# A change to a kernel

A Trainium2 kernel in raw Bass. Each change is traced through the code before it is run; then its result is given, and at the end why.

## The inputs

From the reference program:

~~~python
D_MODEL = 2048
BATCH = 1
SEQ = 128
DEPTH = 2
DEC_BATCH = 1
DEC_SEQ = 128
PAST_LEN = 128
GRID_W = 64
D_MIX = D_MODEL
HEAD_DIM = 128
N_HEADS = (D_MIX // 2) // HEAD_DIM
N_KV_HEADS = 2
GROUP = N_HEADS // N_KV_HEADS
D_ATTN = N_HEADS * HEAD_DIM
D_KV = N_KV_HEADS * HEAD_DIM
ROPE_THETA = 10000.0
Q_BLOCK = 128
D_CONV = D_MIX // 4
CONV_WIDTH = 3
D_RWKV = D_MIX // 4
RWKV_HEAD = 64
RWKV_HEADS = D_RWKV // RWKV_HEAD
DECAY_RANK = 32
A_RANK = 32
GATE_RANK = 96
D_RWKV_IN = 3 * D_RWKV + DECAY_RANK + A_RANK + GATE_RANK
D_IN = D_ATTN + 2 * D_KV + 3 * D_CONV + D_RWKV_IN
SPLIT_IN = [D_ATTN, D_ATTN + D_KV, D_ATTN + 2 * D_KV, D_ATTN + 2 * D_KV + D_CONV,
            D_ATTN + 2 * D_KV + 2 * D_CONV, D_ATTN + 2 * D_KV + 3 * D_CONV]
SPLIT_RWKV = [D_RWKV, 2 * D_RWKV, 3 * D_RWKV, 3 * D_RWKV + DECAY_RANK,
              3 * D_RWKV + DECAY_RANK + A_RANK]
D_FF = -(-(8 * D_MODEL) // (3 * 256)) * 256
N_MOD = 6
EPS = 1e-6
GN_EPS = 64e-5
def setup_inputs(seed: int = 0) -> dict:
    key = jax.random.key(seed)
    ks = jax.random.split(key, 32)
    def nrm(i, shape, scale):
        return jax.random.normal(ks[i], shape, jnp.float32) * scale
    L, D = DEPTH, D_MODEL
    return {
        'x_prompt': nrm(0, (BATCH, SEQ, D), 1.0),
        'x_sample': nrm(1, (DEC_BATCH, DEC_SEQ, D), 1.0),
        'cache_k': nrm(2, (DEC_BATCH, L, PAST_LEN, N_KV_HEADS, HEAD_DIM), 1.0),
        'cache_v': nrm(3, (DEC_BATCH, L, PAST_LEN, N_KV_HEADS, HEAD_DIM), 1.0),
        'state_rwkv': nrm(4, (DEC_BATCH, L, 2, RWKV_HEADS, RWKV_HEAD, RWKV_HEAD), 0.1),
        'c': nrm(5, (DEC_BATCH, D), 1.0),
        'c_ctx': nrm(6, (D,), 1.0),
        'w_ada': nrm(7, (L, D, N_MOD * D), D ** -0.5),
        'b_ada': nrm(8, (L, N_MOD * D), 0.01),
        'norm_g': 1.0 + nrm(9, (L, 4, D), 0.05),
        'w_in': nrm(10, (L, D, D_IN), D ** -0.5),
        'q_norm': 1.0 + nrm(11, (L, HEAD_DIM), 0.05),
        'k_norm': 1.0 + nrm(12, (L, HEAD_DIM), 0.05),
        'conv_w': nrm(13, (L, CONV_WIDTH, D_CONV), CONV_WIDTH ** -0.5),
        'rwkv_mu': 0.5 + nrm(14, (L, D_RWKV_IN), 0.1),
        'rwkv_w0': nrm(15, (L, 2, D_RWKV), 1.0),
        'rwkv_w_up': nrm(16, (L, 2, DECAY_RANK, D_RWKV), 0.1),
        'rwkv_a0': nrm(17, (L, 2, D_RWKV), 0.1),
        'rwkv_a_up': nrm(18, (L, 2, A_RANK, D_RWKV), 0.1),
        'rwkv_g_up': nrm(19, (L, GATE_RANK, D_RWKV), GATE_RANK ** -0.5),
        'rwkv_k_k': 0.85 + nrm(20, (L, D_RWKV), 0.02),
        'rwkv_k_a': 1.0 + nrm(21, (L, D_RWKV), 0.02),
        'rwkv_r_k': nrm(22, (L, RWKV_HEADS, RWKV_HEAD), 0.1),
        'rwkv_ln_g': 1.0 + nrm(23, (L, D_RWKV), 0.05),
        'rwkv_ln_b': nrm(24, (L, D_RWKV), 0.01),
        'w_out': nrm(25, (L, D_MIX, D), D_MIX ** -0.5),
        'w_gate': nrm(26, (L, D, D_FF), D ** -0.5),
        'w_up': nrm(27, (L, D, D_FF), D ** -0.5),
        'w_down': nrm(28, (L, D_FF, D), D_FF ** -0.5),
    }
def setup_inputs(seed=0):
    import zlib
    import numpy as np
    out = dict(_drawn_inputs(seed))
    spreads = {}
    factors = {'state_rwkv': 8.0, 'q_norm': 8.0, 'rwkv_ln_g': 6.694, 'rwkv_ln_b': 54.455}
    for name, (base, spread) in spreads.items():
        noise = np.random.default_rng([zlib.crc32(name.encode()), seed]).standard_normal(out[name].shape)
        drawn = base * np.exp(spread * noise) if base else spread * noise
        out[name] = __import__('jax').numpy.asarray(drawn.astype(out[name].dtype))
    for name, factor in factors.items():
        out[name] = (out[name] * factor).astype(out[name].dtype)
    return out
~~~

## The kernel

This version passes the check below. Parts that the changes do not touch are left out, as marked.

~~~python
from contextlib import ExitStack
import numpy as np
import concourse.bass as bass
from concourse import mybir
F32 = mybir.dt.float32
F32R = mybir.dt.float32r
U32 = mybir.dt.uint32
ALU = mybir.AluOpType
ACT = mybir.ActivationFunctionType
AX = mybir.AxisListType.X
P = 128
LAYERS = 2
D = 2048
KT = D // P
NW = 512
HD = 128
# ... lines 17 to 33 left out
LEVELS = 6
# ... lines 35 to 46 left out
Q_LAYER = Q_FFN + FF_TILES * 6
C_ID, C_BO, C_BM, C_LV = 0, 128, 256, 384
C_I2 = C_LV + LEVELS * HALF
# ... lines 50 to 66 left out
def constants():
# ... lines 68 to 73 left out
    for n in range(LEVELS):
        both = same(1 << n) - same(2 << n)
# ... lines 76 to 81 left out
    half = HD // 2
    inv = (np.float32(1.0) / (np.float32(10000.0) ** (np.arange(0, half, 2, dtype=np.float32) / np.float32(half))))
# ... lines 84 to 95 left out
def hybrid_trunk(nc, A, O):
    ctx = ExitStack()
    with ctx:
        def sb(name, shape, dt=F32, at=ctx):
            return at.enter_context(nc.sbuf_tensor(name, shape, dt))
# ... lines 101 to 126 left out
        bank = [ctx.enter_context(nc.psum_tensor(f"bank{i}", [P, NW], F32)) for i in range(8)]
# ... lines 128 to 134 left out
            rows1 = sb("rows1", [P, 2, NW], F32, ph)
            xs1 = sb("xs1", [P, 2, D], F32, ph)
            tf1 = sb("tf1", [P, 2, NW], F32, ph)
            csf = sb("csf", [P, 3, P], F32, ph)
        with ExitStack() as ph:
            qk = sb("qk", [P, 10, HD], F32, ph)
            scr = sb("scr", [P, 20, HD], F32, ph)
            qst = sb("qst", [P, 124], F32, ph)
            with ExitStack() as ph2:
                chT = sb("chT", [P, 2, 4, P], F32, ph2)
                mT = sb("mT", [P, 4, 2, 130], F32, ph2)
                cv = sb("cv", [P, 4, 2, P], F32, ph2)
            with ExitStack() as ph2:
                qT = sb("qT", [P, NH, P], F32, ph2)
                kT = sb("kT", [P, NKV, 256], F32, ph2)
                pr = sb("pr", [P, NH, 256], F32, ph2)
                proj = sb("proj", [P, 2, D_IN], F32, ph2)
        with ExitStack() as ph:
            uT = sb("uT", [P, 14, 2, 130], F32, ph)
            with ExitStack() as ph2:
                tmp3 = sb("tmp3", [P, 3, 2, P], F32, ph2)
                rkv = sb("rkv", [P, 3, 2, P], F32, ph2)
                kk = sb("kk", [P, 2, P], F32, ph2)
                ksq = sb("ksq", [P, 2, P], F32, ph2)
                nrm = sb("nrm", [P, 2, P], F32, ph2)
                xwa = sb("xwa", [64, 2, P], F32, ph2)
                xg = sb("xg", [GATE_RANK, 2, P], F32, ph2)
                wS = sb("wS", [64, 2, P], F32, ph2)
                gS = sb("gS", [GATE_RANK, P], F32, ph2)
                sa_ = sb("sigaa", [P, 4, 2, P], F32, ph2)
                gT = sb("gT", [P, 2, P], F32, ph2)
                cs = sb("cs", [P, 2, 2, 129], F32, ph2)
                E1 = sb("E1", [P, 2, 2, 129], F32, ph2)
                E2 = sb("E2", [P, 2, 2, 129], F32, ph2)
                amid = sb("amid", [P, 8], F32, ph2)
                kd = sb("kd", [P, 2, 2, P], F32, ph2)
                KR = sb("KR", [P, 2, 2, 2, P], F32, ph2)
                be = sb("be", [P, 2, 2, P], F32, ph2)
                ga = sb("ga", [P, 2, 2, P], F32, ph2)
                AE = sb("AE", [P, 2, 4, 256], F32, ph2)
# ... lines 175 to 181 stand in the diff
        with ExitStack() as ph:
            o = sb("o", [P, 2, D], F32, ph)
            with ExitStack() as ph2:
                xs2 = sb("xs2", [P, 2, D], F32, ph2)
                tf2 = sb("tf2", [P, 2, NW], F32, ph2)
            with ExitStack() as ph2:
                sg = sb("sg", [P, 2, NW], F32, ph2)
                ff = sb("ff", [P, 2, NW], F32, ph2)
                ffH = sb("ffH", [P, 4, 256], F32R, ph2)
                ffL = sb("ffL", [P, 4, 256], F32R, ph2)
        qc, qs = scr[:, 0:10], scr[:, 10:20]
        pT = scr[:, 0:16].rearrange("p (k h) t -> p k h t", k=2)
        sig = [sa_[:, d].rearrange("p g t -> p (g t)") for d in range(2)]
        aa = [sa_[:, 2 + d].rearrange("p g t -> p (g t)") for d in range(2)]
        yy = sig + aa
        bg0 = kd
        CT = tmp3[:].rearrange("p n g t -> p (n g t)")[:, 0:8 * HALF].rearrange("p (d s t) -> p d s t", d=2, s=4)
        U = ga[:].rearrange("p d g t -> p (d g t)").rearrange("p (d s t) -> p d s t", d=2, s=4)
        Rs = sa_[:, 2:4].rearrange("p d g t -> p (d g) t")
        SA = be[:].rearrange("p d g t -> p (d g) t")
        bgt = cs[:].rearrange("p d g t -> p (d g t)")[:, 0:4 * P].rearrange("p (d n j) -> p d n j", d=2, n=2)
        passed = sem("passed")
        con_in, c_in, x_in = sem("con_in"), sem("c_in"), sem("x_in")
        cs_done = sem("cs_done")
        raw_full = [sem(f"raw_full{n}") for n in range(SLOTS)]
        hi_ready, lo_ready = sem("hi_ready"), sem("lo_ready")
        chunk_used = sem("chunk_used")
        rows_out, ada_post = sem("rows_out"), sem("ada_post")
        evac_v, evac_s = sem("evac_v"), sem("evac_s")
        par_rows, par_tabs = sem("par_rows"), sem("par_tabs")
        prm_zero, cols_T = sem("prm_zero"), sem("cols_T")
        end_pe, end_act, end_dve, end_pool = sem("end_pe"), sem("end_act"), sem("end_dve"), sem("end_pool")
        vsteps, fsteps = sem("vsteps"), sem("fsteps")
        sq_in, ms_in, rs_in, xs_in = sem("sq_in"), sem("ms_in"), sem("rs_in"), sem("xs_in")
        nt_T, nt_f, nt_hi, nt_lo = sem("nt_T"), sem("nt_f"), sem("nt_hi"), sem("nt_lo")
        rg_m, rg_T = sem("rg_m"), sem("rg_T")
        rr_v, rp_T = sem("rr_v"), sem("rp_T")
        ac_v, rw_S1, rw_S1s, rw_W2, rw_R2 = (sem(n) for n in ("ac_v", "rw_S1", "rw_S1s", "rw_W2", "rw_R2"))
        cv_T, cv_ch, cv_z, cv_m, cv_out = sem("cv_T"), sem("cv_ch"), sem("cv_z"), sem("cv_m"), sem("cv_out")
        at_ms, at_rs, at_qk, at_T = sem("at_ms"), sem("at_rs"), sem("at_qk"), sem("at_T")
# ... lines 222 to 230 left out
        rw_bo, rw_bon, rw_bg, rw_bgT, rw_bgs = sem("rw_bo"), sem("rw_bon"), sem("rw_bg"), sem("rw_bgT"), sem("rw_bgs")
# ... lines 232 to 269 left out
        def dyn(ap, start, size):
            return ap[:, bass.ds(start, size)]
        block = ctx.enter_context(nc.Block())
        @block.sync
        def _(sp):
# ... lines 275 to 282 left out
            def load_tile(q, w, n0, width=NW):
                for c in range(CPT):
                    load(q, c, w[:, 2 * c:2 * c + 2, bass.ds(n0, width)], width)
            def load_down(q, w, j):
                for c in range(2 * OUT_TILES):
                    n0 = (c // 2) * NW
                    load(q, c, w[:, bass.ds(j * 4 + 2 * (c % 2), 2), n0:n0 + NW])
            with sp.Fori(0, LAYERS) as l:
# ... lines 291 to 293 left out
                with sp.Fori(0, 8) as i:
                    load_tile(ql + Q_ADA01 + i * 2, wada, i * NW)
                with sp.Fori(0, WIN_TILES - 1) as i:
                    load_tile(ql + Q_WIN + i * 2, win, i * NW)
                load_tile(ql + Q_WIN + (WIN_TILES - 1) * 2, win, (WIN_TILES - 1) * NW, WIN_LAST)
                with sp.Fori(0, 16) as i:
                    load_tile(ql + Q_ADA2 + i * 2, wada, i * NW + 2 * D)
                with sp.Fori(0, OUT_TILES) as i:
# ... lines 302 to 304 left out
                with sp.Fori(1, FF_TILES) as j:
# ... lines 306 to 311 left out
        def _(act):
            def hi(q, c0, c1, width=NW):
                for c in range(c0, c1):
# ... lines 315 to 318 left out
            def tile_done(q):
                act.wait_ge(chunk_used, q * 4 + (CPT + SLOTS))
            def evac(q, out, b, width=NW):
                tile_done(q)
# ... lines 323 to 418 left out
            def rwkv(l):
# ... lines 420 to 422 left out
                with act.Fori(0, FT) as f:
                    it = act.snap(l * FT + f)
                    qa = act.snap(l * Q_LAYER + Q_ADA2 + f * 8)
                    act.activation(wS[:], wla[:, :, bass.ds(f * P, P)], ACT.Copy)
                    act.activation(gS[:], wg[:, bass.ds(f * P, P)], ACT.Copy).then_inc(rw_stage, 1)
# ... lines 428 to 448 left out
                    part = bass.ds(f * 3, 3)
# ... lines 450 to 452 left out
                    def levels(n, q, first=False):
                        for w in range(2):
                            for d in range(2):
                                if w or not first:
                                    act.wait_ge(lv_U, n + (2 * w + d + 3))
                                    act.activation(U[:, d], bank[d][:, 0:4 * HALF].rearrange("p (s t) -> p s t", s=4),
                                                   ACT.Copy).then_inc(lv_Us, 1)
                            if w == 0 and first:
                                act.wait_ge(rw_bgT, it + 1)
                                act.activation(bgt, bank[7][:].rearrange("p (d n j) -> p d n j", d=2, n=2),
                                               ACT.Copy).then_inc(rw_bgs, 1)
                    levels(it * (2 * LEVELS), qa + 2, first=True)
                    with act.Fori(1, LEVELS // 2) as v:
                        levels(act.snap(it * (2 * LEVELS) + v * 4), act.snap(qa + 2 + v * 2))
                    for half, (done, said) in enumerate(((rw_S1, rw_S1s), (rw_SA, rw_SAs))):
                        act.wait_ge(done, it + 1)
                        for d in range(2):
                            hs = halves[d][half]
# ... lines 471 to 484 left out
                    act.activation(actH[:, bass.ds(f + 12, 1), :], yy[0].unsqueeze(1), ACT.Copy).then_inc(rw_hi, 1)
                    act.wait_ge(st_out, it * 32 + 32)
                    settle(act)
            def ffn(l):
                ql = l * Q_LAYER
                def gate(q, j):
                    tile_done(q)
# ... lines 492 to 501 left out
                with act.Fori(1, FF_TILES) as j:
                    qb = act.snap(ql + (Q_FFN - 2) + j * 6)
# ... lines 504 to 517 left out
            with act.Fori(0, LAYERS) as l:
                ql = act.snap(l * Q_LAYER)
# ... lines 520 to 576 left out
        def _(pool):
# ... lines 578 to 585 left out
            with pool.Fori(0, LAYERS) as l:
# ... lines 587 to 609 left out
                with pool.Fori(0, FT) as f:
                    it = pool.snap(l * FT + f)
                    for h in range(2):
                        hs = slice(RH * h, RH * h + RH)
                        e = pool.tensor_copy(s0bd[hs, :, hs], s0all[hs, :, bass.ds(f, 1), :].rearrange("p d f j -> p (d f) j"))
# ... lines 615 to 632 left out
                    pool.wait_ge(lv_C, it * (2 * LEVELS) + 2)
# ... lines 634 to 639 left out
                    with pool.Fori(1, LEVELS) as v:
                        n = pool.snap(it * (2 * LEVELS) + v * 2)
                        for d in range(2):
                            pool.wait_ge(lv_U, n + (d + 1))
                            settle(pool)
                            pool.tensor_tensor(CT[:, d], AC[:, d],
                                               con[:, bass.ds(v * HALF + C_LV, HALF)].unsqueeze(1).broadcast_to([P, 4, HALF]),
                                               ALU.mult).then_inc(lv_C, 1)
                    pool.wait_ge(lv_C, it * (2 * LEVELS) + 2 * LEVELS)
# ... lines 649 to 659 left out
        def _(pe):
# ... lines 661 to 679 left out
            def ada_chunks(q, c0, c1, b):
                for c in range(c0, c1):
                    pe.wait_ge(raw_full[c % SLOTS], q * 8 + 16 * (c // SLOTS + 1))
                    for n in range(2):
                        k = 2 * c + n
                        strip = 32 * (k % 4)
                        e = mm(bank[b][strip:strip + 32, :], csR[:, 2 * k:2 * k + 32], rawW[:, c % SLOTS, n], k < 4, k >= KT - 4)
                    e.then_inc(chunk_used, 1)
            def turn_rows(rows, b):
                for j in range(4):
                    e = mm(bank[b][:, 2 * j:2 * j + 2], rows[:, j * P:(j + 1) * P], con[:, C_SELT:C_SELT + 2])
                return e
            def ada(q, a):
                for t in range(2):
                    pe.wait_ge(rows_out, a + (t + 1))
                    ada_chunks(q + 2 * t, 0, CPT, 2 * t)
                for t in range(2):
                    pe.wait_ge(rows_out, a + (t + 3))
                    turn_rows(rows1[:, t], 4 + t).then_inc(ada_post, 1)
# ... lines 699 to 785 left out
                for g in range(2):
                    for f in range(4):
                        c = OFF_CONV + which * D_CONV + f * P
                        e = pe.transpose(bank[b0 + g][:, f * P:(f + 1) * P], proj[:, g, c:c + P], ident)
                    e.then_inc(cv_T, 1)
            def conv_in(l):
                evacuated(l, 5)
                conv_turn(l, 2, 4)
                pe.wait_ge(at_oa, l * 2 + 2)
                pe.wait_ge(at_ov, l * 2 + 2)
                conv_turn(l, 1, 6)
            def conv_gate(l):
                pe.wait_ge(cv_ch, l * 2 + 2)
                conv_turn(l, 0, 4)
            def turn_u(l, b):
                evacuated(l, 6 + b)
                for g in range(2):
                    if b == 0:
                        pe.wait_ge(cv_m, l * 2 + (g + 1))
                    elif b == 1:
                        pe.wait_ge(cv_out, l * 2 + (g + 1))
                    else:
                        pe.wait_ge((u_a, u_v)[g], l * 3 + 1)
                    for j in range(4):
                        c = OFF_RW + (4 * b + j) * P
                        e = pe.transpose(bank[(6, 4)[b % 2] + g][:, j * P:(j + 1) * P], proj[:, g, c:c + P], ident)
                    e.then_inc(u_T, 1)
            def turn_low(l):
                evacuated(l, 9)
                pe.wait_ge(u_a, l * 3 + 2)
                settle(pe)
                for g in range(2):
                    c = OFF_RW + 12 * P
                    pe.transpose(bank[4][0:64, g * P:(g + 1) * P], proj[:, g, c:c + 64], ident)
                    e = pe.transpose(bank[4][0:GATE_RANK, 256 + g * P:256 + (g + 1) * P], proj[:, g, c + 64:c + 160], ident)
                e.then_inc(u_T, 1)
            def rwkv(l):
                pe.wait_ge(lr_act, l + 1)
                settle(pe)
                with pe.Fori(0, FT) as f:
# ... lines 826 to 831 stand in the diff
                        mm(bank[2][:, d * 256:(d + 1) * 256], wS[32:64, d], flat(xwa[32:64]))
                    mm(bank[6][:, 0:256], gS[:], flat(xg[:])).then_inc(rw_lr, 1)
                    pe.wait_ge(rw_sq, it + 1)
                    mm(bank[0][:, 0:256], blk1, flat(ksq[:])).then_inc(rw_nrm, 1)
                    pe.wait_ge(rw_v, it + 1)
                    pe.wait_ge(rw_s0, it + 2)
                    for g in range(2):
                        pe.transpose(bank[3][:, g * P:(g + 1) * P], rkv[:, 2, g], ident)
# ... lines 840 to 847 stand in the diff
                            pe.wait_ge(rw_Vt, it + 1)
                            pe.wait_ge(rw_S0s, it + 1)
                        for m, left in enumerate((be, ga)):
                            if d == 1 and m == 1:
                                pe.wait_ge(rw_mA, it * 2 + 1)
                                settle(pe)
                            for g in range(2):
                                for h in range(2):
                                    hs = slice(RH * h, RH * h + RH)
# ... lines 857 to 863 stand in the diff
                            n = 2 * d + g
                            if g == 1:
                                mm(bank[6][:, n * P:(n + 1) * P], KR[:, d, g, 0], S0s[:, d], True, False)
                            for h in range(2):
                                e = mm(bank[6][:, n * P + h * RH:n * P + (h + 1) * RH], BF[:, d, 2 * g + h, 0:P],
                                       Vt[:, g, h * RH:(h + 1) * RH], g == 0, True)
# ... lines 870 to 879 stand in the diff
                                pe.wait_ge(lv_X, n + (2 * w + d + 1))
                                settle(pe)
                                for s in range(4):
                                    for hs in halves[0]:
                                        e = mm(bank[d][hs, s * HALF:(s + 1) * HALF], CT[hs, d, s], X[hs, d, s, 0:HALF])
                                e.then_inc(lv_U, 1)
                            if w == 1 and first:
                                pe.wait_ge(lv_X0, it + 1)
                            for d in range(2):
                                if w == 0 and first:
                                    continue
                                pe.wait_ge(lv_Us, m + (2 * w + d - 1))
                                settle(pe)
                                for s in range(4):
                                    for hs in halves[0]:
                                        out = bank[2 + d][hs, s * P:(s + 1) * P]
# ... lines 896 to 915 stand in the diff
                        pe.wait_ge(ready, it + 1)
                        settle(pe)
                        for g in range(2):
                            for h in range(2):
                                for d in range(2):
                                    n, hs = 2 * d + g, halves[d][half]
# ... lines 922 to 930 stand in the diff
                                for h in range(2):
                                    for d in range(2):
                                        n, (one, two) = 2 * d + g, halves[d]
# ... lines 934 to 939 stand in the diff
                            mm(bank[0][:, P:256], S0s[:, 0], KR[:, 0, 1, 1], True, False)
                            mm(bank[0][:, P:256], S0s[:, 1], KR[:, 1, 1, 1], False, False)
                        for h in range(2):
                            hs = slice(RH * h, RH * h + RH)
                            for d in range(2):
                                mm(bank[0][hs, g * P:(g + 1) * P], SA[:, 2 * d + g, hs], AE[:, d, 2 * g + h, P:256],
                                   g == 0 and d == 0, False)
                                e = mm(bank[0][hs, g * P:(g + 1) * P], Vt[:, g, hs], BF[:, d, 2 * g + h, P:256], False, d == 1)
                    e.then_inc(rw_Y, 1)
                    for d in range(2):
                        for h in range(2):
                            hs = slice(RH * h, RH * h + RH)
# ... lines 952 to 961 stand in the diff
                    pe.wait_ge(ff_u, l * FF_TILES + (j + 1))
                    for g in range(2):
                        for k in range(4):
                            e = pe.transpose(bank[4 + g][:, k * P:(k + 1) * P], ff[:, g, k * P:(k + 1) * P], ident)
                        e.then_inc(ff_T, 1)
                def down(s, j):
                    pe.wait_ge(ff_hi, l * (2 * FF_TILES) + (j * 2 + 2))
                    pe.wait_ge(ff_lo, l * (2 * FF_TILES) + (j * 2 + 2))
                    for n in range(4):
                        if n >= 2:
                            pe.wait_ge(dn_out, l * (4 * FF_TILES) + (j * 4 + (n + 3)))
                        for c in range(2):
                            i = 2 * n + c
                            pe.wait_ge(lo_ready, s * 4 + (i + 1))
                            for m in range(2):
                                k = 2 * c + m
                                for g in range(2):
                                    out = bank[(6 if n % 2 == 0 else 4) + g][:]
                                    Hk, Lk = ffH[:, k, g * P:(g + 1) * P], ffL[:, k, g * P:(g + 1) * P]
                                    mm(out, Hk, hiW[:, i % LEAD, m], k == 0, False)
                                    mm(out, Hk, loW[:, i % SLOTS, m], False, False)
                                    e = mm(out, Lk, hiW[:, i % LEAD, m], False, k == 3)
                            e.then_inc(chunk_used, 1)
                gemm(sl + S_FFN, (0, 1), normed=l * 16 + 8)
                gemm(sl + (S_FFN + 2), (2, 3))
                with pe.Fori(1, FF_TILES) as j:
                    sb_ = pe.snap(sl + (S_FFN - 2) + j * 6)
                    pe.wait_ge(ff_g, l * FF_TILES + j)
                    gemm(sb_, (0, 1))
                    pe.wait_ge(dn_out, l * (4 * FF_TILES) + j * 4)
                    turn(j - 1)
                    gemm(sb_ + 2, (2, 3))
                    down(sb_ + 4, j - 1)
                pe.wait_ge(dn_out, l * (4 * FF_TILES) + 4 * FF_TILES)
                turn(FF_TILES - 1)
                down(sl + (S_FFN + 4 + 6 * (FF_TILES - 1)), FF_TILES - 1)
            pe.sem_inc(chunk_used, SLOTS)
            pe.sem_inc(lv_U, 2)
            pe.wait_ge(con_in, 16)
# ... lines 1001 to 1003 left out
            with pe.Fori(0, LAYERS) as l:
                ql = pe.snap(l * Q_LAYER)
                with pe.Fori(0, 4) as i:
                    ada(pe.snap(ql + Q_ADA01 + i * 4), pe.snap(l * 8 + i * 2))
# ... lines 1008 to 1014 left out
                sl = pe.snap(l * S_LAYER)
# ... lines 1016 to 1058 left out
        def _(dve):
# ... lines 1060 to 1062 left out
            def lo(s, c0, c1, width=NW):
                for c in range(c0, c1):
# ... lines 1065 to 1068 left out
            def tile_done(q):
                dve.wait_ge(chunk_used, q * 4 + (CPT + SLOTS))
            def evac(q, out, b, width=NW):
                tile_done(q)
                dve.tensor_copy(out, bank[b][:, 0:width]).then_inc(evac_v, 1)
            mod = modT[:].rearrange("p m k g -> p (m k g)")
            def ada(q, i, a):
                for t in range(2):
                    qt = q + 2 * t
                    tile_done(qt)
                    dve.tensor_copy(rows1[:, t], bank[2 * t][:]).then_inc(rows_out, 1)
                for t in range(2):
                    dve.wait_ge(ada_post, a + (t + 1))
                    dve.tensor_copy(mod[:, bass.ds(i * 16 + 8 * t, 8)], bank[4 + t][:, 0:8])
# ... lines 1083 to 1217 left out
                    win(l, 54 + w, 55 + w)
                S.sync()
                for g in range(2):
                    dve.wait_ge(cv_T, l * 6 + (5 + g))
                    TT(mixF[:, 8:12, g * P:(g + 1) * P], cv[:, :, g], bank[4 + g][:].rearrange("p (f t) -> p f t", f=4),
                       ALU.mult).then_inc(cv_out, 1)
            def turn_u(l, b):
                dve.wait_ge(u_T, l * 7 + (2 * b + 2))
                dve.tensor_copy(uT[:, 4 * b:4 * b + 4, 1, 1:129],
                                bank[(6, 4)[b % 2] + 1][:].rearrange("p (f t) -> p f t", f=4)).then_inc(u_v, 1)
            def rwkv(l):
                lr = ((12, 64, xwa), (13, GATE_RANK, xg))
                for n, (k, w, out) in enumerate(lr):
                    S.mark(TT(tmp3[0:w, n], uT[0:w, k, :, 0:128], uT[0:w, k, :, 2:130], ALU.add))
                S.sync()
                for n, (k, w, out) in enumerate(lr):
                    S.mark(TS(tmp3[0:w, n], tmp3[0:w, n], muh[0:w, k:k + 1], None, ALU.mult))
                S.sync()
                for n, (k, w, out) in enumerate(lr):
                    e = STT(out[:], uT[0:w, k, :, 1:129], omu[0:w, k:k + 1], tmp3[0:w, n], ALU.mult, ALU.add)
                e.then_inc(lr_mix, 1)
                dve.wait_ge(lr_mix, l + 1)
                settle(dve)
                flat = lambda t: t.rearrange("p g t -> p (g t)")
                with dve.Fori(0, FT) as f:
                    it = dve.snap(l * FT + f)
                    qa = dve.snap(l * Q_LAYER + Q_ADA2 + f * 8)
                    R.start(it)
                    for n in range(3):
                        a = uT[:, bass.ds(f + 4 * n, 1)]
                        R.mark(TT(tmp3[:, n:n + 1], a[:, :, :, 0:128], a[:, :, :, 2:130], ALU.add))
                    R.sync()
                    for n in range(3):
                        R.mark(TS(tmp3[:, n], tmp3[:, n], dyn(muh, f + 4 * n, 1), None, ALU.mult))
                    R.sync()
                    for n in range(3):
                        a = uT[:, bass.ds(f + 4 * n, 1), :, 1:129].rearrange("p f g t -> p (f g) t")
                        e = STT(rkv[:, n], a, dyn(omu, f + 4 * n, 1), tmp3[:, n], ALU.mult, ALU.add)
                    e.then_inc(rw_v, 1)
                    dve.wait_ge(rw_v, it + 1)
# ... lines 1258 to 1263 stand in the diff
                        for g in range(2):
                            R.mark(dve.tensor_tensor_scan(cs[:, d, g, 1:129], ones, sig[d][:, g * P:(g + 1) * P], 0.0,
                                                          ALU.mult, ALU.add))
                    dve.wait_ge(rw_nrm, it + 1)
                    TS(flat(nrm[:]), bank[0][:, 0:256], KK_EPS, None, ALU.add).then_inc(rw_ns, 1)
                    R.sync()
                    mid = cs[:, :, :, 64:65].rearrange("p d g o -> p d (g o)")
                    TS(amid[:, 0:4].rearrange("p (d g) -> p d g", d=2), mid, ALPHA, None, ALU.mult)
                    TS(amid[:, 4:8].rearrange("p (d g) -> p d g", d=2), mid, -ALPHA, None, ALU.mult).then_inc(rw_c, 1)
                    dve.wait_ge(rw_aa, it + 1)
                    for d in range(2):
                        R.mark(TS(flat(kd[:, d]), aa[d], dyn(col, f + COL_KA, 1), dyn(oka, f, 1), ALU.mult, ALU.add))
                    R.mark(dve.tensor_copy(flat(gT[:]), bank[6][:, 0:256]))
                    R.sync()
                    for d in range(2):
                        R.mark(TT(kd[:, d], kd[:, d], k_, ALU.mult))
                    dve.wait_ge(rw_rs, it + 1)
                    R.step(dve.reciprocal(ksq[:], ksq[:]))
                    R.step(TT(kk[:], kk[:], ksq[:], ALU.mult))
                    for d in range(2):
                        R.mark(TT(flat(be[:, d]), flat(kk[:]), aa[d], ALU.mult))
                    R.sync()
                    dve.wait_ge(rw_E, it + 1)
                    for d in range(2):
                        Ei, Ex, Ev = ((E1[:, d, :, 1:129], E1[:, d, :, 0:128], E2[:, d, :, 1:129]) if d == 0 else
                                      (E2[:, d, :, 0:128], E2[:, d, :, 1:129], E1[:, d, :, 0:128]))
                        TT(KR[:, d, :, 0], kk[:], Ex, ALU.mult)
                        TT(KR[:, d, :, 1], r_, Ei, ALU.mult)
                        TT(ga[:, d], kd[:, d], Ev, ALU.mult)
                        TT(be[:, d], be[:, d], Ev, ALU.mult).then_inc(rw_kr, 1)
                    dve.wait_ge(rw_Vt, it + 1)
                    for d, mid in ((0, E2[:, 0, 1, 0:1]), (1, E1[:, 1, 1, 128:129])):
                        e = TS(S0s[:, d], bank[3][:, 256 + d * P:256 + (d + 1) * P], mid, None, ALU.mult)
                    e.then_inc(rw_S0s, 1)
                    for d in range(2):
                        dve.wait_ge(rw_A, it * 2 + (d + 1))
                        if d == 0:
                            dve.wait_ge(ab_z, l + 1)
                        mask = con[:, C_TRI + d * 256:C_TRI + (d + 1) * 256].bitcast(U32).unsqueeze(1).broadcast_to([P, 2, 256])
                        settle(dve)
                        for m, (dst, done) in enumerate(((AE, rw_mA), (BF, rw_m))):
                            for h in range(2):
                                e = dve.copy_predicated(dst[:, d, h:4:2], mask,
                                                        bank[AB_BANK[d][m][h]][:].rearrange("p (g t) -> p g t", g=2))
                            e.then_inc(done, 1)
                    part = bass.ds(f * 3, 3)
                    dve.wait_ge(mix_hi, it + 1)
                    TT(actL[:, part], mixF[:, part], actH[:, part].bitcast(F32), ALU.subtract)
                    R.mark(TT(nrm[:], kd[:, 0], kd[:, 1], ALU.add))
                    R.step(TS(ksq[:], r_, dyn(col, f + COL_RK, 1), None, ALU.mult))
                    TT(nrm[:], nrm[:], ksq[:], ALU.mult).then_inc(rw_bo, 1)
                    for d, end in ((0, E1[:, 0, 0, 128:129]), (1, E2[:, 1, 0, 0:1])):
                        TS(bg0[:, d, 0], be[:, d, 0], end, None, ALU.mult)
                        e = TS(bg0[:, d, 1], ga[:, d, 0], end, None, ALU.mult)
# ... lines 1318 to 1326 stand in the diff
                                    dve.wait_ge(lv_U, n + (d + 3))
                                    TT(X[:, d, :, 0:HALF], X[:, d, :, 0:HALF],
                                       bank[d][:, 0:4 * HALF].rearrange("p (s t) -> p s t", s=4), ALU.add).then_inc(lv_X, 1)
                                else:
# ... lines 1331 to 1359 stand in the diff
                    dve.wait_ge(rw_vr, it + 1)
                    R.step(dve.reciprocal(y3, y3))
                    R.step(TT(y0, y0, y3, ALU.mult))
                    R.step(TS(y0, y0, dyn(col, f + COL_LG, 1), dyn(col, f + COL_LB, 1), ALU.mult, ALU.add))
                    R.step(TT(y0, y0, flat(nrm[:]), ALU.add))
                    TT(y0, y0, flat(gT[:]), ALU.mult).then_inc(rw_o, 1)
# ... lines 1366 to 1371 stand in the diff
                sl = l * S_LAYER
                def gate(q):
                    tile_done(q)
                    for g in range(2):
                        dve.wait_ge(ff_s, gate.base + (g + 1))
                        e = TT(sg[:, g], sg[:, g], bank[g][:], ALU.mult)
                    e.then_inc(ff_g, 1)
                def up(q, j):
                    tile_done(q)
                    dve.wait_ge(ff_g, l * FF_TILES + (j + 1))
                    for g in range(2):
                        e = TT(ff[:, g], sg[:, g], bank[2 + g][:], ALU.mult)
                    e.then_inc(ff_u, 1)
                def turned(j):
                    for g in range(2):
                        dve.wait_ge(ff_hi, l * (2 * FF_TILES) + (j * 2 + (g + 1)))
                        TT(ffL[:, :, g * P:(g + 1) * P], bank[4 + g][:].rearrange("p (k t) -> p k t", k=4),
                           ffH[:, :, g * P:(g + 1) * P].bitcast(F32), ALU.subtract).then_inc(ff_lo, 1)
                def down(q, n):
                    dve.wait_ge(chunk_used, q * 4 + (2 * n + 2 + SLOTS))
                    for g in range(2):
                        out = o[:, g, n * NW:(n + 1) * NW]
                        e = TT(out, out, bank[(6 if n % 2 == 0 else 4) + g][:], ALU.add)
                    e.then_inc(dn_out, 1)
                def down_all(q, s, last=False):
                    for n in range(4):
                        if n < 2 or not last:
                            lo(s, 4 + 2 * n, 6 + 2 * n)
                        down(q, n)
                lo(sl + S_FFN, 4, 12)
                gate.base = l * (2 * FF_TILES)
                gate(ql + Q_FFN)
                lo(sl + (S_FFN + 2), 4, 12)
                up(ql + Q_FFN + 2, 0)
                with dve.Fori(1, FF_TILES) as j:
                    qb = dve.snap(ql + (Q_FFN - 2) + j * 6)
                    sb_ = dve.snap(sl + (S_FFN - 2) + j * 6)
                    lo(sb_, 4, 12)
                    gate.base = l * (2 * FF_TILES) + j * 2
# ... lines 1411 to 1428 left out
            with dve.Fori(0, LAYERS) as l:
                ql = dve.snap(l * Q_LAYER)
                S.start(l)
                dve.memset(prm[:, 0], 0.0).then_inc(prm_zero, 1)
                with dve.Fori(0, 4) as i:
                    ada(dve.snap(ql + Q_ADA01 + i * 4), i, dve.snap(l * 8 + i * 2))
# ... lines 1435 to 1440 left out
                sl = dve.snap(l * S_LAYER)
# ... lines 1442 to 1523 left out
~~~

## The check

Each version is built for the chip and then run in the instruction-level simulator with its race detector on. The run must end, and the outputs must be finite and agree with the reference within bounds. A version can fail by a data race, a semaphore race, a deadlock, NaN or inf, wrong values, a read of memory that it has not written, or a refusal by the build. The simulator fills memory that was never written with NaN and refuses most reads of bytes that still belong to an earlier tile. The race detector takes semaphore waits and drains, with what follows from them, as order. Queue order serves between TensorE's matmuls and transposes, except in the row-tile case below; on another engine it does not order a compute instruction's write after an earlier compute instruction's read, whatever the distance. It also counts as data races, when nothing orders them, two engines on one PSUM bank and 32-partition quadrant, reads included; two matmuls from different row tiles of one tiling mode into one bank and quadrant; and two Pool instructions in which different Q7 cores both read or both write the same 16 partitions, the cores being counted from each operand's start partition. A wait on an engine's compute instruction covers its earlier compute instructions. Most reads of SBUF or PSUM bytes last written under another tensor's name are refused, padding included.

## Change 1, to the kernel above

~~~diff
--- before.py
+++ after.py
@@ -175,7 +175,7 @@
                 BF = sb("BF", [P, 2, 4, 256], F32, ph2)
                 AC = sb("AC", [P, 2, 4, HALF], F32, ph2)
                 X = sb("X", [P, 2, 4, P], F32, ph2)
-                rows3 = sb("rows3", [P, NW], F32, ph2)
+                rows3 = sb("rows3", [P, 2, NW], F32, ph2)
                 Vt = sb("Vt", [P, 2, P], F32, ph2)
                 S0s = sb("S0s", [P, 2, P], F32, ph2)
                 STs = sb("STs", [P, 2, RH], F32, ph2)
@@ -826,6 +826,7 @@
                     it = pe.snap(l * FT + f)
                     qa = pe.snap(l * Q_LAYER + Q_ADA2 + f * 8)
                     flat = lambda t: t.rearrange("p g t -> p (g t)")
+                    ada_chunks(qa, 0, 8, 7)
                     pe.wait_ge(rw_stage, it + 1)
                     for d in range(2):
                         mm(bank[1][:, d * 256:(d + 1) * 256], wS[0:32, d], flat(xwa[0:32]))
@@ -840,8 +841,9 @@
                     for d in range(2):
                         e = pe.transpose(bank[3][:, 256 + d * P:256 + (d + 1) * P], s0bd[:, d], ident)
                     e.then_inc(rw_VS, 1)
+                    pe.wait_ge(rr_v, it * 4 + 1)
+                    ada_chunks(qa + 2, 0, 6, 7)
                     pe.wait_ge(rw_sig, it + 1)
-                    ada_chunks(qa, 0, 4, 7)
                     for d in range(2):
                         pe.wait_ge(rw_kr, it * 2 + (d + 1))
                         if d == 1:
@@ -857,7 +859,7 @@
                                     e = mm(bank[AB_BANK[d][m][h]][:, g * 256:(g + 1) * 256], left[hs, d, g],
                                            KR[hs, d, g].rearrange("p a t -> p (a t)"))
                         e.then_inc(rw_A, 1)
-                    ada_chunks(qa, 4, 6, 7)
+                    ada_chunks(qa + 2, 6, 8, 7)
                     pe.wait_ge(rw_m, it * 2 + 2)
                     for d in range(2):
                         for g in range(2):
@@ -870,10 +872,9 @@
                     e.then_inc(rw_R, 1)
                     pe.wait_ge(rw_bo, it + 1)
                     mm(bank[3][:, 0:256], blk1, flat(nrm[:])).then_inc(rw_bon, 1)
-                    ada_chunks(qa, 6, 8, 7)
                     pe.wait_ge(rw_bv, it + 1)
                     settle(pe)
-                    def levels(n, m, q, v, first=False):
+                    def levels(n, m, v, first=False):
                         for w in range(2):
                             for d in range(2):
                                 pe.wait_ge(lv_C, n + (2 * w + d + 1))
@@ -896,20 +897,19 @@
                                         mm(out[:, 0:HALF], X[hs, d, s, HALF:P], U[hs, d, s])
                                         e = mm(out[:, HALF:P], U[hs, d, s], X[hs, d, s, HALF:P])
                                 e.then_inc(lv_XM, 1)
-                            if w == 0:
+                            if w == 0 and v < 2:
                                 pe.wait_ge(rr_v, it * 4 + v + 1)
-                                turn_rows(rows3[:], 5).then_inc(rp_T, 1)
+                                turn_rows(rows3[:, v], 5).then_inc(rp_T, 1)
                             if w == 0 and first:
                                 pe.wait_ge(rw_bg, it + 1)
                                 for d in range(2):
                                     for k in range(2):
                                         e = pe.transpose(bank[7][:, (2 * d + k) * P:(2 * d + k + 1) * P], bg0[:, d, k], ident)
                                 e.then_inc(rw_bgT, 1)
-                            ada_chunks(q, 4 * w, 4 * w + 4, 4)
-                    levels(it * (2 * LEVELS), it * (2 * LEVELS - 2), qa + 2, 0, first=True)
-                    with pe.Fori(1, LEVELS // 2) as v:
-                        levels(pe.snap(it * (2 * LEVELS) + v * 4), pe.snap(it * (2 * LEVELS - 2) + v * 4),
-                               pe.snap(qa + 2 + v * 2), v)
+                            c0 = (0, 1, 2, 3, 4, 6, 8)[2 * v + w]
+                            ada_chunks(qa + 4, c0, (0, 1, 2, 3, 4, 6, 8)[2 * v + w + 1], 4)
+                    for v in range(LEVELS // 2):
+                        levels(it * (2 * LEVELS) + v * 4, it * (2 * LEVELS - 2) + v * 4, v, first=v == 0)
                     pe.wait_ge(rw_bgs, it + 1)
                     pe.wait_ge(lv_X, it * (2 * LEVELS) + (2 * LEVELS + 2))
                     for half, (ready, done) in enumerate(((rw_Rs, rw_S1), (rw_R2, rw_SA))):
@@ -922,9 +922,10 @@
                                     e = mm(bank[7][hs, n * P + h * RH:n * P + (h + 1) * RH], X[hs, d, 2 * g + h, HALF:P],
                                            Rs[hs, n, h * RH:(h + 1) * RH])
                         e.then_inc(done, 1)
+                        ada_chunks(qa + 6, 4 * half, 4 * half + 2, 3)
                         if half == 0:
-                            pe.wait_ge(rr_v, it * 4 + 4)
-                            turn_rows(rows3[:], 5).then_inc(rp_T, 1)
+                            pe.wait_ge(rr_v, it * 4 + 3)
+                            turn_rows(rows3[:, 0], 5).then_inc(rp_T, 1)
                             pe.wait_ge(rw_S1s, it + 1)
                             settle(pe)
                             for g in range(2):
@@ -934,6 +935,7 @@
                                         e = mm(bank[6][two, n * P + h * RH:n * P + (h + 1) * RH],
                                                AE[one, d, 2 * g + h, two], SA[one, n, h * RH:(h + 1) * RH])
                             e.then_inc(rw_W2, 1)
+                            ada_chunks(qa + 6, 2, 4, 3)
                     pe.wait_ge(rw_SAs, it + 1)
                     for g in range(2):
                         if g == 1:
@@ -952,10 +954,13 @@
                             mm(bank[1][hs, d * RH:(d + 1) * RH], SA[:, 2 * d, hs], bgt[:, d, 0, hs], True, False)
                             e = mm(bank[1][hs, d * RH:(d + 1) * RH], Vt[:, 0, hs], bgt[:, d, 1, hs], False, True)
                     e.then_inc(rw_ST, 1)
+                    ada_chunks(qa + 6, 6, 8, 3)
                     pe.wait_ge(rw_y, it + 1)
                     mm(bank[2][:, 0:256], blkm, yy[0]).then_inc(rw_mean, 1)
                     pe.wait_ge(rw_y2, it + 1)
                     mm(bank[2][:, 256:512], blkm, yy[1]).then_inc(rw_var, 1)
+                    pe.wait_ge(rr_v, it * 4 + 4)
+                    turn_rows(rows3[:, 1], 5).then_inc(rp_T, 1)
             def ffn(l):
                 sl = l * S_LAYER
                 def turn(j):
@@ -1258,6 +1263,8 @@
                     r_, k_, v_ = (rkv[:, n] for n in range(3))
                     R.step(TS(kk[:], k_, dyn(col, f + COL_KK, 1), None, ALU.mult))
                     TT(ksq[:], kk[:], kk[:], ALU.mult).then_inc(rw_sq, 1)
+                    tile_done(qa)
+                    dve.tensor_copy(rows3[:, 0], bank[7][:]).then_inc(rr_v, 1)
                     R.mark(dve.memset(cs[:, :, :, 0:1], 0.0))
                     dve.wait_ge(rw_sig, it + 1)
                     for d in range(2):
@@ -1318,9 +1325,9 @@
                     e.then_inc(rw_bg, 1)
                     dve.wait_ge(rw_bon, it + 1)
                     TT(flat(nrm[:]), bank[3][:, 0:256], flat(v_), ALU.mult).then_inc(rw_bv, 1)
-                    tile_done(qa)
-                    dve.tensor_copy(rows3[:], bank[7][:]).then_inc(rr_v, 1)
-                    def levels(n, m, q, v, first=False):
+                    tile_done(qa + 2)
+                    dve.tensor_copy(rows3[:, 1], bank[7][:]).then_inc(rr_v, 1)
+                    def levels(n, m, v, first=False):
                         for w in range(2):
                             for d in range(2):
                                 if w == 0 and first:
@@ -1331,29 +1338,29 @@
                                     dve.wait_ge(lv_XM, m + (2 * w + d - 1))
                                     TT(X[:, d], X[:, d], bank[2 + d][:].rearrange("p (s t) -> p s t", s=4),
                                        ALU.add).then_inc(lv_X, 1)
-                            if w == 0:
+                            if w == 0 and v < 2:
                                 dve.wait_ge(rp_T, it * 4 + v + 1)
                                 dve.tensor_copy(mod[:, bass.ds(f * 32 + v * 8 + 64, 8)], bank[5][:, 0:8])
-                        tile_done(q)
-                        dve.tensor_copy(rows3[:], bank[4][:]).then_inc(rr_v, 1)
-                    levels(it * (2 * LEVELS), it * (2 * LEVELS - 2), qa + 2, 0, first=True)
-                    with dve.Fori(1, LEVELS // 2) as v:
-                        levels(dve.snap(it * (2 * LEVELS) + v * 4), dve.snap(it * (2 * LEVELS - 2) + v * 4),
-                               dve.snap(qa + 2 + v * 2), v)
+                    for v in range(LEVELS // 2):
+                        levels(it * (2 * LEVELS) + v * 4, it * (2 * LEVELS - 2) + v * 4, v, first=v == 0)
+                    tile_done(qa + 4)
+                    dve.tensor_copy(rows3[:, 0], bank[4][:]).then_inc(rr_v, 1)
                     dve.wait_ge(rw_W2, it + 1)
                     for d in range(2):
                         two = halves[d][1]
                         e = TT(Rs[two, 2 * d:2 * d + 2], Rs[two, 2 * d:2 * d + 2],
                                bank[6][two, 2 * d * P:(2 * d + 2) * P].rearrange("p (n i) -> p n i", n=2), ALU.add)
                     e.then_inc(rw_R2, 1)
-                    dve.wait_ge(rp_T, it * 4 + 4)
-                    dve.tensor_copy(mod[:, bass.ds(f * 32 + 88, 8)], bank[5][:, 0:8])
+                    dve.wait_ge(rp_T, it * 4 + 3)
+                    dve.tensor_copy(mod[:, bass.ds(f * 32 + 80, 8)], bank[5][:, 0:8])
                     y0, y1, y2, y3 = yy
                     dve.wait_ge(rw_Y, it + 1)
                     dve.tensor_copy(y0, bank[0][:, 0:256]).then_inc(rw_y, 1)
                     dve.wait_ge(rw_y, it + 1)
                     dve.wait_ge(rw_mean, it + 1)
                     TT(y0, y0, bank[2][:, 0:256], ALU.subtract).then_inc(rw_yc, 1)
+                    tile_done(qa + 6)
+                    dve.tensor_copy(rows3[:, 1], bank[3][:]).then_inc(rr_v, 1)
                     dve.wait_ge(rw_yc, it + 1)
                     dve.wait_ge(rw_var, it + 1)
                     TS(y2, bank[2][:, 256:512], GN_EPS, None, ALU.add).then_inc(rw_vs, 1)
@@ -1366,6 +1373,8 @@
                     dve.wait_ge(rw_hi, it + 1)
                     TT(actL[:, bass.ds(f + 12, 1)], y0.unsqueeze(1), actH[:, bass.ds(f + 12, 1)].bitcast(F32),
                        ALU.subtract).then_inc(rw_lo, 1)
+                    dve.wait_ge(rp_T, it * 4 + 4)
+                    dve.tensor_copy(mod[:, bass.ds(f * 32 + 88, 8)], bank[5][:, 0:8])
                     R.end()
             def ffn(l):
                 ql = l * Q_LAYER
~~~

### Trace

1. Hunks in order.
- `rows3` grows from `[P, NW]` to `[P, 2, NW]`, adding 2048 bytes per partition.
- PE, top of the `f` loop: all eight chunks of tile `qa` go into bank 7, before the `rw_stage` wait.
- PE, after `rw_VS`: a wait for `rr_v` at it*4+1, then `qa+2` chunks 0..5 into bank 7.
- PE, after the A products: `qa+2` chunks 6, 7 into bank 7.
- PE: the last `qa` chunks after `rw_bon` are removed, and `levels` loses `q`.
- PE `levels`: turns only for v < 2, from `rows3[:, v]`; `qa+4` goes to bank 4 in uneven pieces; the v loop becomes a Python loop.
- PE halves: `qa+6` goes into bank 3, the turn takes `rows3[:, 0]` after it*4+3, and a fourth turn stands at the end.
- DVE: four copies to `rows3` (bank 7, bank 7, bank 4, bank 3), and four `mod` copies at +64, +72, +80, +88.

2. Are all chunks consumed once and in load order? `qa`: 0..7. `qa+2`: 0..5, then 6, 7. `qa+4` uses (0,1,2,3,4,6,8): pieces 0, 1, 2, 3, 4-5, 6-7 for (v,w) = (0,0) to (2,1). `qa+6`: half 0 gives 0-1, then 2-3; half 1 gives 4-5; after `rw_ST` come 6-7. Each tile totals 8 `chunk_used`, as `q * 4` with q rising by 2 expects. The load order on `sp` is the same, so no wait on `raw_full` is skipped or doubled.

3. Can `rows3` be overwritten early? Slot 0 is written at rr_v 1, turned at rp_T 1, and DVE waits for rp_T 1 at v=0 before the third copy. Slot 1 is written at rr_v 2, turned at v=1, and DVE waits for rp_T 2 before the fourth copy. Next trip, slot 0 is rewritten after rp_T 3 was waited for, slot 1 after rp_T 4. For it=1 the numbers are 5, 6, 7, 8 on both sides. The SBUF slots are safe, and the count meets every wait.

4. Bank 7 at the top of the trip: is its previous content read out? Within a layer PE has waited for `rw_SAs` at it+1 before Y; ACT's lines that evacuate bank 7 are left out, but that wait is the one that announces SA. For f=0, `turn_u` with b=2 wrote bank 7, DVE copied it out before `lr_mix`, and PE waits for `lr_act`. ACT's line between those two is left out. Nothing suspicious is printed here.

5. Second tile into bank 7: PE has `pe.wait_ge(rr_v, it * 4 + 1)` before `ada_chunks(qa + 2, 0, 6, 7)`. DVE's first copy of bank 7 carries that increment. For it=0 the wait is 1 and the copy raises 0 to 1. The overwrite of tile `qa` is ordered by it.

6. Who reads tile `qa+2` out of bank 7, and what stands after it? DVE, in its order: `rw_bg`, wait `rw_bon`, `.then_inc(rw_bv, 1)`, `tile_done(qa + 2)`, then `dve.tensor_copy(rows3[:, 1], bank[7][:]).then_inc(rr_v, 1)`. That copy raises rr_v to it*4+2.
PE's next writes to bank 7 are the bg transposes: `e = pe.transpose(bank[7][:, (2 * d + k) * P:...], bg0[:, d, k], ident)`, at v=0, w=0. All four 128-column pieces of the bank are overwritten in all 128 partitions.
The last printed waits before them for it=0 are: `rw_bon`'s producer order, `rw_bv` at 1, `lv_C` at 1 and 2, `lv_X` at 1 and 2, `rr_v` at `it * 4 + v + 1` = 1, and `rw_bg` at 1.

7. Does one of these cover the copy? `rw_bv` and `rw_bg` are both incremented by DVE instructions before the copy, so neither says anything about it. `rr_v` at 1 is met by the first copy, long before. In the old text the copy of bank 7 was itself number 1, so the same expression guarded the bank; now the guarding value is 2, and PE asks for 2 only at v=1.
`lv_X`: DVE's first increment in this trip waits for `lv_U` at n+3. With `pe.sem_inc(lv_U, 2)` that is PE's own first-level U of this trip. PE's `lv_X` wait at n+1 precedes that U, so it must be met by earlier counts; the final wait of `2 * LEVELS + 2` fits an offset of two, which meets the wait at n+2 as well. They therefore do not cover the copy.
`lv_C` comes from Pool. Lines 615 to 632 and 634 to 639 are left out, so a Pool wait on this copy is not seen; no printed Pool line uses `rr_v`.
`lv_Us` is skipped by `if w == 0 and first: continue`, and `lv_X0` is waited for only at w=1.

8. Follow the schedule. After `rw_bv`, DVE starts a 512-column fp32 PSUM copy while PE issues first-level U products, four turn matmuls, and then the transposes into the same bank. PE writing and DVE reading bank 7 in the same quadrants have no order between them. The Trainium skill's PSUM page says a TensorE write beside a VectorE read of one bank and quadrant raises a collision and is not arbitrated. If the transposes land first, the ada rows are destroyed too. For it=1 the wait is 5 against a copy numbered 6; for the last trip, 29 against 30 with eight trips. The defect repeats every trip.

9. Remaining places, briefly. Bank 3: PE waits for `lv_X` at it*12+14 before half 0, so DVE's reads of `bank[2 + d]` are over. Next trip's transposes into bank 3 wait for DVE's `rw_v`, later than the fourth copy. Bank 5: its four reads are each separated by rr_v and later waits; the last one now follows `rw_lo`, but next trip's A products wait for `rw_kr`, which is after it. After the last trip the output gemm lines are left out.
Bank 4: next use in a trip is after DVE's third copy, which the rr_v 3 wait in half 0 covers.

10. Deadlock? PE waits for rr_v 1 after giving `rw_nrm` and `rw_VS`; DVE needs only `rw_v`, its own steps and eight chunks already issued. The last pair: PE issues `qa+6` chunks 6-7 before `rw_y`, DVE waits for them after `rw_mean`, and PE's final wait follows `rw_var`. No cycle appears.

11. Weighing. Space cannot be formed from the printed lines, and 2 KiB is little. The one fault found is the stale `rr_v` value ahead of the bg transposes: an unordered DVE read and PE write of bank 7, present on every trip and met in the first. Damaged `mod` values would be a possible consequence, but the missing order itself holds on every schedule. The forecast is a data race on that PSUM bank.

Verdict before the run: it fails with a data race (chance of passing: 4 in 100).

### Result

The version failed with a data race.

~~~text
PsumBankConflict: PSUM bank conflict (core 0): PE WRITE(bank7) and the earlier DVE READ(bank7) both use PSUM bank 7, partitions 0-31, and nothing orders them: the earlier instruction is DVE instruction #273 and engine PE is only synchronized with DVE instructions through #272.
Prior Instruction I-7365 : DVE TensorCopy wait:S[chunk_used]>=R[DVE_tmp_7362] out=[dt.float32@rows3_set+512:[[1024, 128], [1, 512]]] in=[dt.float32@bank7_set:[[512, 128], [1, 512]]]  update:S[rr_v]++1
Current Instruction I-4370 :  PE Matmult wait:S[rw_bg]>=R[PE_tmp_4239] out=[dt.float32@bank7_set:[[512, 128], [1, 128]]] in=[dt.float32@con_set:[[1731, 128], [1, 128]], dt.float32@kd_set:[[512, 128], [1, 128]]] start_tensor_calc=True stop_tensor_calc=True is_transpose=True tile_size=(128, 128) tile_position=(0, 0) 
~~~

## Trying a fix

Steps 6 to 8 found this fault: DVE #273 is the `rows3[:, 1]` copy of bank 7, PE's `bg0` transpose is covered only through #272, and `rw_bg` precedes the copy. The transposes need `rr_v` at `it * 4 + 2`. The last `mod` read of bank 5, now after `rw_lo`, likely lacks cover likewise.

~~~diff
--- before.py
+++ after.py
@@ -903,4 +903,5 @@
                             if w == 0 and first:
                                 pe.wait_ge(rw_bg, it + 1)
+                                pe.wait_ge(rr_v, it * 4 + 2)
                                 for d in range(2):
                                     for k in range(2):
@@ -1371,9 +1372,9 @@
                     R.step(TT(y0, y0, flat(nrm[:]), ALU.add))
                     TT(y0, y0, flat(gT[:]), ALU.mult).then_inc(rw_o, 1)
+                    dve.wait_ge(rp_T, it * 4 + 4)
+                    dve.tensor_copy(mod[:, bass.ds(f * 32 + 88, 8)], bank[5][:, 0:8])
                     dve.wait_ge(rw_hi, it + 1)
                     TT(actL[:, bass.ds(f + 12, 1)], y0.unsqueeze(1), actH[:, bass.ds(f + 12, 1)].bitcast(F32),
                        ALU.subtract).then_inc(rw_lo, 1)
-                    dve.wait_ge(rp_T, it * 4 + 4)
-                    dve.tensor_copy(mod[:, bass.ds(f * 32 + 88, 8)], bank[5][:, 0:8])
                     R.end()
             def ffn(l):
~~~

The added wait is met only by the second copy, whose eight chunks PE has issued before it, so no cycle arises. The third increment needs `qa + 4` chunks issued later. Moving the last `mod` copy ahead of `rw_lo` needs only PE's turn after `rw_var`, and covers that read for later users. No space changes. Left-out ACT and output lines could still hide a second conflict, at bank 3 or at the trip's start, but the printed orders look complete. Chance of passing: 79 in 100.

The patched version passed the check.

The patched version passed, though it was not run on a chip. The added wait cures the bank 7 fault: PE's `bg0` transposes can no longer start ahead of the copy. The moved `mod` copy is more order than the message asks for: its missing cover was a guess at left-out output lines, no run tested that hunk alone, and `rw_lo` now also waits for the fourth turn.

## Why change 1 failed

The check counts two engines on one PSUM bank and 32-partition quadrant as a data race unless something orders them. The Trainium skill's PSUM page says that the hardware does not arbitrate and raises `PSUM_COLLISION`. Before the change the bank 7 copy was itself increment it*4+1, so the turn's wait at v=0 also protected the transposes. On a chip the harm comes when the two overlap, or when the tile is overwritten before it is copied; not run.

The trace in hindsight. The forecast was right. Steps 6 and 7 decided it, and both hold. Step 9 is loose on one point: the increment of `rr_v` to it*4+2 stands before DVE's first `mod` copy out of bank 5, so `rr_v` does not separate that read from the second turn; PE's `lv_X` waits at v=1, w=0 do. Steps 4, 7 and 9 rested partly on left-out lines: ACT's evacuation of bank 7, Pool's lines before `lv_C`, and the gemm lines after the last trip. Step 9 also relied on `AB_BANK`, whose values are not printed. The message settles the `lv_C` doubt, since nothing ordered the pair. The patched version shows no fault in the remaining places, but it moved the last `mod` copy, so its pass does not say whether the place after `rw_lo` was at fault.

To carry over. When a change adds an earlier increment to a counted semaphore, recount every wait on it, and check each access, to PSUM or SBUF, that relied on the old number, including accesses that merely stand after the wait.
